# A change to a kernel

A Trainium2 kernel in raw Bass. Each change is traced through the code before it is run; then its result is given, and at the end why.

## The inputs

From the reference program:

~~~python
D_MODEL = 1024
BATCH = 1
SEQ = 256
DEPTH = 2
HEAD_DIM = 64
N_HEADS_DIFF = 4
N_HEADS_DIL = 6
N_HEADS_MOBA = 6
N_HEADS_MIX = N_HEADS_DIFF + N_HEADS_DIL + N_HEADS_MOBA
MIX_WIDTH = N_HEADS_MIX * HEAD_DIM
DIFF_HALF = HEAD_DIM // 2
ROPE_THETA = 500000.0
ROPE_FRACTION = 4
DILATED_PAIRS = ((128, 1), (512, 4), (2048, 16))
MOBA_BLOCK = 256
MOBA_TOPK = 3
MOBA_Q_CHUNK = 64
Q_BLOCK = 128
MEM_LEN = 256
N_HEADS_MEM = 4
MEM_WIDTH = N_HEADS_MEM * HEAD_DIM
D_FF = -(-(8 * D_MODEL) // (3 * 256)) * 256
EPS = 1e-6
kernel_name = "hymba_style_diff_dilated_moba_hybrid"
_drawn_inputs = setup_inputs
def setup_inputs(seed: int = 0) -> dict:
    key = jax.random.key(seed)
    ks = iter(jax.random.split(key, 40))
    def nrm(shape, scale):
        return jax.random.normal(next(ks), shape, dtype=jnp.float32) * scale
    def gain(shape):
        return 1.0 + nrm(shape, 0.02)
    L = DEPTH
    return {
        "x": nrm((BATCH, SEQ, D_MODEL), 1.0),
        "mem": nrm((BATCH, MEM_LEN, D_MODEL), 1.0),
        "positions": jnp.broadcast_to(jnp.arange(SEQ, dtype=jnp.int32)[None, :], (BATCH, SEQ)),
        "norm_mix": gain((L, D_MODEL)),
        "w_in": nrm((L, D_MODEL, 3 * MIX_WIDTH), D_MODEL ** -0.5),
        "qn_diff": gain((L, DIFF_HALF)),
        "kn_diff": gain((L, DIFF_HALF)),
        "lambda_q1": nrm((L, DIFF_HALF), 0.1),
        "lambda_k1": nrm((L, DIFF_HALF), 0.1),
        "lambda_q2": nrm((L, DIFF_HALF), 0.1),
        "lambda_k2": nrm((L, DIFF_HALF), 0.1),
        "subln_diff": gain((L, HEAD_DIM)),
        "qn_dil": gain((L, HEAD_DIM)),
        "kn_dil": gain((L, HEAD_DIM)),
        "qn_moba": gain((L, HEAD_DIM)),
        "kn_moba": gain((L, HEAD_DIM)),
        "w_out": nrm((L, MIX_WIDTH, D_MODEL), MIX_WIDTH ** -0.5),
        "norm_cross": gain((L, D_MODEL)),
        "norm_mem": gain((L, D_MODEL)),
        "w_mq": nrm((L, D_MODEL, MEM_WIDTH), D_MODEL ** -0.5),
        "w_mkv": nrm((L, D_MODEL, 2 * MEM_WIDTH), D_MODEL ** -0.5),
        "qn_mem": gain((L, HEAD_DIM)),
        "kn_mem": gain((L, HEAD_DIM)),
        "w_mo": nrm((L, MEM_WIDTH, D_MODEL), MEM_WIDTH ** -0.5),
        "norm_ffn": gain((L, D_MODEL)),
        "w_gate_up": nrm((L, D_MODEL, 2 * D_FF), D_MODEL ** -0.5),
        "w_down": nrm((L, D_FF, D_MODEL), D_FF ** -0.5),
    }
def setup_inputs(seed=0):
    import zlib
    import numpy as np
    out = dict(_drawn_inputs(seed))
    spreads = {}
    factors = {'norm_mix': 2.747,
     'qn_diff': 6.413,
     'kn_diff': 6.077,
     'lambda_q1': 8.0,
     'subln_diff': 4.376,
     'qn_dil': 8.0,
     'kn_dil': 8.0,
     'qn_moba': 8.0,
     'kn_moba': 8.0,
     'norm_cross': 8.0,
     'norm_mem': 8.0,
     'qn_mem': 8.0,
     'kn_mem': 8.0,
     'norm_ffn': 2.97}
    for name, (base, spread) in spreads.items():
        noise = np.random.default_rng([zlib.crc32(name.encode()), seed]).standard_normal(out[name].shape)
        drawn = base * np.exp(spread * noise) if base else spread * noise
        out[name] = __import__('jax').numpy.asarray(drawn.astype(out[name].dtype))
    for name, factor in factors.items():
        out[name] = (out[name] * factor).astype(out[name].dtype)
    return out
~~~

## The kernel

This version passes the check below. Parts that the changes do not touch are left out, as marked.

~~~python
import math
from contextlib import ExitStack
import numpy as np
import concourse.bass as bass
from concourse import mybir
P = 128
F32 = mybir.dt.float32
F32R = mybir.dt.float32r
I32 = mybir.dt.int32
ALU = mybir.AluOpType
ACT = mybir.ActivationFunctionType
AX_X = mybir.AxisListType.X
D = 1024
SEQ = 256
DEPTH = 2
HD = 64
HEADS = 16
DIFF, DIL, MOBA = 4, 6, 6
MEM_HEADS = 4
MEM_W = MEM_HEADS * HD
# ... lines 21 to 23 left out
T = SEQ // P
# ... lines 25 to 38 left out
SOFTMAXES = [(h, (h % 2) * HD + a * 32, 32) for h in range(DIFF) for a in range(2)]
SOFTMAXES += [(h, (h % 2) * HD, HD) for h in range(DIFF, HEADS)]
NS = len(SOFTMAXES)
# ... lines 42 to 49 left out
        self.sem, self.per_layer = sem, per_layer
    def at(self, layer, k):
        return layer * self.per_layer + k
def trunk(nc, x, mem, w, gains, consts, out):
    with ExitStack() as ctx:
        def sb(name, shape, dt=F32):
            return ctx.enter_context(nc.sbuf_tensor(name, shape, dt))
        def signal(name, per_layer=1):
            return Signal(ctx.enter_context(nc.semaphore(name)), per_layer)
# ... lines 59 to 63 left out
        both = sb("both", [P, 2, KC, SEQ], F32R)
        thi, tlo = both[:, 0], both[:, 1]
        mhi, mlo = (sb(n, [P, KC, SEQ], F32R) for n in ("mhi", "mlo"))
        qkv = sb("qkv", [P, T, 3 * D])
        qT_at = nc.sbuf_base
        qT = sb("qT", [P, KC, SEQ])
        kT = sb("kT", [P, KC, SEQ])
        hhi = nc.alloc_sbuf_tensor_at("hhi", [P, KC, SEQ], F32R, offset=qT_at)
        hlo = nc.alloc_sbuf_tensor_at("hlo", [P, KC, SEQ], F32R, offset=qT_at + 4 * KC * SEQ)
        sq = sb("sq", [P, T * D])
        prob = [sq[:, 512 * b:512 * b + 512] for b in range(4)]
# ... lines 75 to 77 left out
        kvm = sb("kvm", [P, T, 2 * MEM_W])
        kmT = sb("kmT", [P, 2, SEQ])
        qm = sb("qm", [P, T, MEM_W])
        qmT = sb("qmT", [P, 2, SEQ])
        om = sb("om", [P, T, MEM_W])
        ahi = [sb(f"ahi{b}", [P, SEQ], F32R) for b in range(2)]
        alo = [sb(f"alo{b}", [P, SEQ], F32R) for b in range(2)]
# ... lines 85 to 89 left out
        rs_diag = qkv[:, 1, 0:SEQ]
        rs_row = qkv[:, 1, SEQ:2 * SEQ]
        m_probT = [qkv[:, 0, 512 * i:512 * i + 512] for i in range(4)]
# ... lines 93 to 132 left out
        nm = sb("nm", [P, NS, T])
        zs = sb("zs", [P, NS, T])
        rz = sb("rz", [P, HEADS, T])
        lam_z = sb("lam_z", [P, 2, T])
        var_x = sb("var_x", [P, T])
        qscale = sb("qscale", [P, T, MEM_HEADS])
        ps = ctx.enter_context(nc.psum_tensor("ps", [P, 8, 512], F32))
        def banks(a, b):
            return ps[:, a:b, :].rearrange("p b n -> p (b n)")
        def quarter(a, q):
            t, h = divmod(q, 2)
# ... lines 144 to 202 left out
        pT_out = signal("pT_out", HEADS)
        pv = signal("pv", HEADS)
        o_read = signal("o_read", 1)
        kmT_ps, kmT_out = signal("kmT_ps", 1), signal("kmT_out", 1)
        qmT_ps, qmT_out = signal("qmT_ps", T), signal("qmT_out", T)
# ... lines 208 to 214 stand in the diff
        gu_done = signal("gu_done", FCH + 1)
        gate_done = signal("gate_done", FCH)
        silu_done = signal("silu_done", FCH)
        glu = signal("glu", FCH)
        act_hi = signal("act_hi", FCH)
# ... lines 220 to 225 left out
        dve_chain = signal("dve_chain")
        pool_chain = signal("pool_chain")
        def rotary(part, rot, scratch):
# ... lines 229 to 233 left out
            cos, sin = (tab[:, part, i, :, at:at + 2 * half].unsqueeze(2).to_broadcast((P, T, groups, 2 * half))
# ... lines 235 to 242 left out
        def raw_level(layer, u, pair=0):
# ... lines 244 to 249 left out
        def fill(u, pair=0):
            return u // RING + pair
        def used_before(layer, u, pair=0):
            return used[u % RING].at(layer, fill(u, pair))
        def used_after(layer, u, pair=0):
            return used[u % RING].at(layer, fill(u, pair) + 1)
        def row_gains(layer, u):
            if not U_MKV <= u < U_OUT:
                return [(slice(0, 2048 if u // 2 != U_MQ // 2 else 4 * MEM_W), None)]
            return [(slice(512 * k, 512 * k + 512), g_rows[:, layer, G_MEM, 4 * (u - U_MKV) + k:4 * (u - U_MKV) + k + 1])
                    for k in range(4)]
        def chunk_of_x(layer, b, q, k):
            t, h = divmod(q, 2)
# ... lines 263 to 276 left out
        def _(sp):
            x_in = x.rearrange("b (t p) d -> p (b t) d", p=P)
            def x_quarter(q):
                t, h = divmod(q, 2)
# ... lines 281 to 339 left out
        def _(pool):
            links = [0]
            def link(ins):
                links[0] += 1
                ins.then_inc(pool_chain.sem, 1)
                pool.wait_ge(pool_chain.sem, links[0])
            def angles():
# ... lines 347 to 353 left out
                for i, quarter in ((0, 0.25), (1, 0.0)):
                    ins = pool.tensor_scalar(turns[:, i], ang[:, i], 1.0 / (2.0 * math.pi), quarter, ALU.mult, ALU.add)
                link(ins)
                link(pool.tensor_scalar(turns, turns, magic, None, ALU.add))
                link(pool.tensor_scalar(turns, turns, -magic, None, ALU.add))
# ... lines 359 to 363 left out
                for n in range(len(TWO_PI)):
                    link(pool.tensor_tensor(flat, flat, two_pi[n], ALU.add))
                link(pool.tensor_scalar(ang[:, 0], ang[:, 0], math.pi / 2, None, ALU.add))
# ... lines 367 to 378 left out
            def norm_heads(y, gain, ready):
                link(pool.tensor_tensor(h_root[:], h_var[:], minus_half[:], ALU.pow))
                r = h_root[:].rearrange("p (t h) -> p t h", t=T).unsqueeze(3).to_broadcast((P, T, 4, HD))
                link(pool.tensor_tensor(y, y, r, ALU.mult))
                pool.tensor_tensor(y, y, gain.unsqueeze(1).unsqueeze(1).to_broadcast((P, T, 4, HD)), ALU.mult)\
# ... lines 384 to 436 left out
        def _(act):
# ... lines 438 to 440 left out
            def split_hi(layer, u, pair=0):
# ... lines 442 to 458 left out
                for cols, gain in row_gains(layer, u):
                    if gain is None:
                        ins = act.activation(whi[s][:, cols], raw[s][:, cols], ACT.Copy)
                    else:
                        ins = act.activation(whi[s][:, cols], raw[s][:, cols], ACT.Copy, scale=gain)
                ins.then_inc(hi_done[s].sem, 1)
            def x_hi(layer, b, q):
# ... lines 466 to 468 left out
                for k in range(4):
                    c, tok, gain = chunk_of_x(layer, b, q, k)
                    ins = act.activation(thi[:, c, tok], ps[:, X_BANKS[b][q], k * P:(k + 1) * P], ACT.Copy, scale=gain)
                ins.then_inc(t_hi.sem, 1)
            def mem_hi(q):
                act.wait_ge(m_ps.sem, q + 1)
                act.activation(quarter(mhi, q), bank_as_chunks(MEM_BANKS[q]), ACT.Copy).then_inc(m_hi.sem, 1)
            def squares_of_x(layer, n, t):
# ... lines 477 to 481 left out
                ins = act.activation(sq[:, t * D:(t + 1) * D], xs[:, t, :], ACT.Square,
                                     accum_out=ss[:, t:t + 1])
                if n == 1 or t == T - 1:
                    ins.then_inc(ss_done.sem, 1)
            for layer in range(DEPTH):
                if layer == 0:
# ... lines 488 to 494 left out
                    act.dma_start(small[:].rearrange("p l n -> p (l n)"),
                                  gains["small"].to_broadcast((P, DEPTH * N_SMALL))).then_inc(s_small.sem, 16)
# ... lines 497 to 502 left out
                def chunk_out(i, t):
# ... lines 504 to 510 left out
                    act.activation(qkv[:, t, 512 * c:512 * c + 512], ps[:, proj_bank(i, t), :], ACT.Copy,
                                   scale=rs[:, 0, t:t + 1]).then_inc(proj_out.sem, 1)
# ... lines 513 to 518 left out
                def qkT_out(e):
# ... lines 520 to 522 left out
                    if e % 2:
                        ins = act.activation(dst[:, j:j + 2, :].rearrange("p k n -> p (k n)"), ps[:, bank, :], ACT.Copy)
                    elif e == 0:
                        ins = act.activation(dst[:, j:j + 2, :].rearrange("p k n -> p (k n)"), ps[:, bank, :], ACT.Copy,
                                             scale=k_col[:, layer, 0:1])
                    else:
                        for n in range(2):
                            ins = act.activation(dst[:, j + n, :], ps[:, bank, SEQ * n:SEQ * n + SEQ], ACT.Copy,
                                                 scale=k_col[:, layer, 1 + n:2 + n])
                    ins.then_inc(qkT_act.sem, 1)
                def exps(n):
                    act.wait_ge(nmax.sem, nmax.at(layer, n + 1))
                    for t, (a, b) in enumerate(((0, P), (P, 3 * P))):
                        ins = act.activation(prob[n % 4][:, a:b], prob[n % 4][:, a:b], ACT.Exp,
                                             bias=nm[:, n, t:t + 1], scale=-1.0,
                                             accum_out=zs[:, n, t:t + 1])
                    ins.then_inc(probs.sem, 1)
                def probT_out(m):
# ... lines 541 to 543 left out
                    act.activation(probT[m % 3], ps[:, 2, 0:384], ACT.Copy).then_inc(pT_out.sem, 1)
                def square_sub():
                    act.wait_ge(o_read.sem, o_read.at(layer, 1))
                    act.activation(om[:], heads[:, :, 0:DIFF * HD], ACT.Square).then_inc(sub_sq.sem, 1)
                def square_keys():
                    act.wait_ge(reduced.sem, reduced.at(layer, 4))
                    act.activation(sqc[:, :, 0:MEM_W], kvm[:, :, 0:MEM_W], ACT.Square).then_inc(km_sq.sem, 1)
                def heads_hi(e):
# ... lines 552 to 555 left out
                    act.activation(hhi[:, H_CHUNKS[e]:H_CHUNKS[e] + 2, :].rearrange("p k n -> p (k n)"), ps[:, H_BANKS[e], :],
                                   ACT.Copy).then_inc(h_hi.sem, 1)
                def mkv_tile(t):
# ... lines 559 to 564 left out
                    act.activation(kvm[:, t, :], ps[:, MKV_BANKS[t], :], ACT.Copy, scale=mem_r[:, t:t + 1])\
                       .then_inc(mkv_out.sem, 1)
                for g in range(6, LAST + 1):
# ... lines 568 to 605 left out
                    if layer == 0 and g == MEM_SQ_AT:
                        act.wait_ge(s_mem.sem, 16)
                        act.wait_ge(ss_done.sem, 1)
                        for t in range(T):
                            ins = act.activation(sq[:, t * D:(t + 1) * D], mem_sb[:, t, :], ACT.Square,
                                                 accum_out=mem_ss[:, t:t + 1])
                        ins.then_inc(s_memss.sem, 1)
                    if layer == 0 and g == LAM_AT + 3:
                        act.wait_ge(s_lam.sem, 1)
                        act.activation(lam_exp[:], lam_dot[:], ACT.Exp).then_inc(s_lam.sem, 1)
                heads_hi(3)
                act.wait_ge(kmT_ps.sem, kmT_ps.at(layer, 1))
                act.activation(kmT[:].rearrange("p j n -> p (j n)"), ps[:, 3, :], ACT.Copy)\
# ... lines 619 to 624 left out
                def query_out(t):
# ... lines 626 to 629 left out
                    act.activation(qm[:, t, :], ps[:, QM_BANKS[t], 0:MEM_W], ACT.Copy).then_inc(mq_out.sem, 1)
                def queryT_out(t):
                    act.wait_ge(qmT_ps.sem, qmT_ps.at(layer, t + 1))
                    act.activation(qmT[:, :, t * P:(t + 1) * P], ps[:, MEM_T_BANKS[t], 0:SEQ].rearrange("p (j n) -> p j n", j=2),
                                   ACT.Copy).then_inc(qmT_out.sem, 1)
                def mem_exps(i):
                    t, j = divmod(i, 2)
# ... lines 637 to 649 stand in the diff
                queryT_out(0)
                x_hi(layer, X_CROSS, 3)
                mem_exps(0)
                mem_exps(1)
                query_out(1)
                act.wait_ge(m_pT_ps.sem, m_pT_ps.at(layer, 1))
                act.activation(m_probT[0], ps[:, M_PT_BANKS[0], :], ACT.Copy).then_inc(m_pT_act.sem, 1)
                queryT_out(1)
                split_hi(layer, U_MO)
# ... lines 659 to 672 stand in the diff
                    squares_of_x(layer, 2, t)
                split_hi(layer, U_FFN + 2)
                def small_step(pair, b):
                    act.wait_ge(used[(U_FFN + b) % RING].sem, used_after(layer, U_FFN + b, pair))
                    if not_first(pair):
                        act.wait_ge(gu_done.sem, gu_done.at(layer, pair * 2 + b - 1))
                    act.activation(small_gu[b], gu_banks(b, 1), ACT.Copy).then_inc(small_out.sem, 1)
# ... lines 680 to 703 left out
                def small_half(j):
# ... lines 705 to 709 left out
                    act.activation(small_gu[1][:, j, :], ps[:, 2 + j, 256:512], ACT.Copy).then_inc(small_out.sem, 1)
# ... lines 711 to 716 left out
        def _(dve):
            links = [0]
            def link(ins):
                links[0] += 1
                ins.then_inc(dve_chain.sem, 1)
                dve.wait_ge(dve_chain.sem, links[0])
# ... lines 723 to 732 left out
            def rsqrt(n):
                v, h, y, t = (a[:, 0:n] for a in (nv, nh, ny, nt))
                dve.tensor_scalar(h, v, -0.5, None, ALU.mult)
                link(dve.tensor_scalar(y.bitcast(I32), v.bitcast(I32), -0.5, 1597463007.0, ALU.mult, ALU.add))
                for _ in range(3):
                    link(dve.tensor_tensor(t, y, h, ALU.mult))
                    link(dve.tensor_tensor(t, t, y, ALU.mult))
                    link(dve.scalar_tensor_tensor(y, t, 1.5, y, ALU.add, ALU.mult))
            def minus_rsqrt(n, out):
                v, h, y, t = (a[:, 0:n] for a in (nv, nh, ny, nt))
                dve.tensor_scalar(h, v, 0.5, None, ALU.mult)
                link(dve.tensor_scalar(y.bitcast(I32), v.bitcast(I32), -0.5, 1597463007.0, ALU.mult, ALU.add))
                for step in range(3):
                    link(dve.tensor_tensor(t, y, h, ALU.mult))
                    link(dve.tensor_tensor(t, t, y, ALU.mult))
                    if step < 2:
                        link(dve.scalar_tensor_tensor(y, t, -1.5, y, ALU.add, ALU.mult))
                    else:
                        link(dve.scalar_tensor_tensor(out, t.rearrange("p (t g) -> p t g", t=T), -1.5,
                                                      y.rearrange("p (t g) -> p t g", t=T), ALU.add, ALU.mult))
            def mean_eps(dst, sums, width):
                link(dve.tensor_scalar(dst, sums, 1.0 / width, EPS, ALU.mult, ALU.add))
# ... lines 755 to 760 left out
            def ask_roots_of_x(layer, norm):
                dve.wait_ge(ss_done.sem, ss_done.at(layer, (1, None, 4)[norm]))
                ask_root(dve.tensor_scalar(nv[:, 0:T], ss[:], 1.0 / D, EPS, ALU.mult, ALU.add))
# ... lines 764 to 766 left out
            def x_lo(layer, b, q):
                dve.wait_ge(t_hi.sem, t_hi.at(layer, 4 * b + place_of_x(layer, b, q) + 1))
                for k in range(4):
                    c, tok, gain = chunk_of_x(layer, b, q, k)
                    ins = dve.scalar_tensor_tensor(tlo[:, c, tok], ps[:, X_BANKS[b][q], k * P:(k + 1) * P], gain,
                                                   thi[:, c, tok].bitcast(F32), ALU.mult, ALU.subtract)
# ... lines 773 to 779 left out
            def per_head(r, heads):
                return r.unsqueeze(3).to_broadcast((P, T, heads, HD))
            def add_to_x(layer, stage, t, bank, scale=None, columns=(0, 1)):
                for c in columns:
# ... lines 784 to 789 left out
                    if scale is None:
                        ins = dve.tensor_tensor(xs[:, t, cols], ps[:, bank(t, c), :], xs[:, t, cols], ALU.add)
                    else:
                        ins = dve.scalar_tensor_tensor(xs[:, t, cols], ps[:, bank(t, c), :], scale[:, t:t + 1],
                                                       xs[:, t, cols], ALU.mult, ALU.add)
                    ins.then_inc(x_new.sem, 1)
            def lambdas():
                dve.wait_ge(s_small.sem, 16)
                for i in range(2):
                    for l in range(DEPTH):
                        link(dve.tensor_tensor_reduce(nt[:, 0:32], lam_in[2 * i][:, l, :], lam_in[2 * i + 1][:, l, :],
                                                      1.0, 0.0, ALU.mult, ALU.add, lam_dot[:, i, l:l + 1]))
# ... lines 802 to 806 left out
            def lambda_ends():
                dve.wait_ge(s_lam.sem, 2)
                link(dve.tensor_tensor(neg_lam[:], lam_exp[:, 1, :], lam_exp[:, 0, :], ALU.subtract))
                for l in range(DEPTH):
                    ins = dve.tensor_scalar(neg_lam[:, l:l + 1], neg_lam[:, l:l + 1], -lam_init(l), None, ALU.add)
# ... lines 812 to 815 left out
            for layer in range(DEPTH):
                if layer == 0:
# ... lines 818 to 822 left out
                    for k in range(4):
# ... lines 824 to 826 left out
                        elif k == 2:
# ... lines 828 to 843 left out
                def reduce_squares(e):
# ... lines 845 to 847 left out
                    dve.tensor_reduce(g32[:, part, :, 0:512 // w], sqc[:].rearrange("p t (g w) -> p t g w", w=w), AX_X,
                                      ALU.add).then_inc(reduced.sem, 1)
# ... lines 850 to 872 left out
                def norm_k(half):
# ... lines 874 to 877 left out
                    if half == 0:
                        dve.tensor_scalar(v[:, :, 0:8], sums[:, :, 0:8], 1.0 / 32, EPS, ALU.mult, ALU.add)
                        two = sums[:, :, 8:16].rearrange("p t (g w) -> p t g w", w=2)
                        link(dve.tensor_tensor(v[:, :, 8:12], two[:, :, :, 0], two[:, :, :, 1], ALU.add))
# ... lines 882 to 887 left out
                    if half == 0:
                        z = y[:, :, 0:256].rearrange("p t (g w) -> p t g w", w=32)
                        dve.tensor_tensor(z, z, r[:, :, 0:8].unsqueeze(3).to_broadcast((P, T, 8, 32)), ALU.mult)
# ... lines 891 to 894 left out
                    dve.tensor_tensor(z, z, r.unsqueeze(3).to_broadcast((P, T, w, HD)), ALU.mult).then_inc(scaled.sem, 1)
                def rope_k(half):
                    dve.wait_ge(s_tab.sem, s_tab.at(layer, 1))
                    dve.wait_ge(scaled.sem, scaled.at(layer, 2 * half + 1))
                    for i, rot in enumerate(ROT[half]):
# ... lines 900 to 903 left out
                        ins = dve.tensor_tensor(v[:, :, :, hi], m[0][:, :, :, hi], m[1][:, :, :, lo], ALU.add)
# ... lines 905 to 918 left out
                def mask_max(n):
# ... lines 920 to 927 left out
                    for t, (a, b) in enumerate(((0, P), (P, 3 * P))):
                        scale = -float(rows) ** -0.5 if kind else q_root[:, t, n:n + 1]
                        ins = dve.tensor_tensor_reduce(prob[n % 4][:, a:b], ps[:, n % 2, a:b], masks[:, kind, a:b],
                                                       scale, -3.0 * NEG, ALU.add, ALU.min,
                                                       nm[:, n, t:t + 1])
                    ins.then_inc(nmax.sem, 1)
                def combine(h):
                    n = 2 * h
                    dve.wait_ge(probs.sem, probs.at(layer, n + 2))
                    link(dve.reciprocal(lam_z[:, 0, :], zs[:, n + 1, :]))
                    link(dve.scalar_tensor_tensor(lam_z[:, 1, :], lam_z[:, 0, :], neg_lam[:, layer:layer + 1],
                                                  zs[:, n, :], ALU.mult, ALU.mult))
                    p1, p2 = prob[n % 4], prob[(n + 1) % 4]
                    for t, (a, b) in enumerate(((0, P), (P, 3 * P))):
                        ins = dve.scalar_tensor_tensor(p1[:, a:b], p2[:, a:b], lam_z[:, 1, t:t + 1], p1[:, a:b],
                                                       ALU.mult, ALU.add)
                    ins.then_inc(combined.sem, 1)
                def diff_out():
                    dve.wait_ge(pv.sem, pv.at(layer, DIFF))
                    r = rz[:, 0:DIFF, :]
                    link(dve.reciprocal(r, zs[:, 0:2 * DIFF:2, :]))
# ... lines 949 to 951 left out
                def variance(squares, done):
                    dve.wait_ge(squares[0].sem, squares[0].at(layer, 1))
                    link(dve.tensor_reduce(h_sums[:], squares[1], AX_X, ALU.add))
                    dve.tensor_scalar(h_var[:], h_sums[:], 1.0 / HD, EPS, ALU.mult, ALU.add).then_inc(done.sem, 1)
                def sub_norm():
                    variance((sub_sq, by_head(om[:], DIFF)), sub_var)
                def divide(m):
                    n = m + DIFF
                    dve.wait_ge(probs.sem, probs.at(layer, n + 1))
                    link(dve.reciprocal(rz[:, m, :], zs[:, n, :]))
                    for t, (a, b) in enumerate(((0, P), (P, 3 * P))):
                        ins = dve.tensor_scalar(prob[n % 4][:, a:b], prob[n % 4][:, a:b], rz[:, m, t:t + 1], None, ALU.mult)
# ... lines 964 to 970 left out
                def add_out0(c, t):
# ... lines 972 to 976 left out
                    dve.tensor_tensor(xs[:, t, cols], ps[:, OUT0_BANKS[2 * c + t], :], xs[:, t, cols], ALU.add)\
                       .then_inc(out0_added.sem, 1)
                def mem_keys():
                    dve.wait_ge(heads_ready.sem, heads_ready.at(layer, 1))
                    variance((km_sq, by_head(sqc[:, :, 0:MEM_W], MEM_HEADS)), km_var)
                for g in range(6, LAST + 1):
# ... lines 983 to 1002 left out
                    if layer == 0 and g == MEM_ROOT_AT:
                        dve.wait_ge(s_memss.sem, 1)
                        ask_root(dve.tensor_scalar(nv[:, 0:T], mem_ss[:], 1.0 / D, EPS, ALU.mult, ALU.add))
# ... lines 1006 to 1032 left out
                def squares_of_second_tile():
                    dve.wait_ge(x_new.sem, x_new.at(layer, 4))
                    dve.tensor_tensor_reduce(sq[:, D:2 * D], xs[:, 1, :], xs[:, 1, :], 1.0, 0.0, ALU.mult, ALU.add, ss[:, 1:2])\
                       .then_inc(ss_done.sem, 1)
                def ask_q(t):
                    dve.wait_ge(ss_done.sem, ss_done.at(layer, t + 2))
                    dve.tensor_scalar(var_x[:, t:t + 1], ss[:, t:t + 1], EPS / D, EPS * EPS, ALU.mult, ALU.add)
                    dve.wait_ge(mq_out.sem, mq_out.at(layer, t + 1))
                    link(dve.tensor_tensor(om[:, t, :], qm[:, t, :], qm[:, t, :], ALU.mult))
                    link(dve.tensor_reduce(nh[:, 4 * t:4 * t + 4], om[:, t, :].rearrange("p (h d) -> p h d", d=HD), AX_X,
                                           ALU.add))
                    ask_root(dve.tensor_scalar(nv[:, 4 * t:4 * t + 4], nh[:, 4 * t:4 * t + 4], 1.0 / HD, var_x[:, t:t + 1],
                                               ALU.mult, ALU.add))
                def take_q(t):
                    take_root()
                    link(dve.tensor_scalar(qscale[:, t, :], ny[:, 4 * t:4 * t + 4], float(HD) ** -0.5, None, ALU.mult))
                def mem_max(i):
                    t, j = divmod(i, 2)
                    dve.wait_ge(m_scores.sem, m_scores.at(layer, i + 1))
                    link(dve.tensor_reduce(mx[:, j:j + 3:2, t], ps[:, i, :].rearrange("p (g n) -> p g n", g=2),
                                           AX_X, ALU.max))
                def mem_shift(i):
                    t, j = divmod(i, 2)
                    dve.scalar_tensor_tensor(nm[:, j:j + 3:2, t], mx[:, j:j + 3:2, t], -1.0,
                                             qscale[:, t, j:j + 3:2], ALU.mult, ALU.mult).then_inc(m_max.sem, 1)
# ... lines 1058 to 1080 stand in the diff
                    x_lo(layer, X_CROSS, q)
                split_lo(layer, U_MQ)
                add_out(1, (0,))
                split_lo(layer, U_MQ + 1)
                x_lo(layer, X_CROSS, 2)
                ask_q(0)
                add_out(1, (1,))
                mem_max(0)
                take_q(0)
                mem_shift(0)
                mem_max(1)
                mem_shift(1)
                x_lo(layer, X_CROSS, 3)
# ... lines 1094 to 1110 stand in the diff
                add_to_x(layer, 1, 1, lambda t, c: 2 * t + c, columns=(0,))
                x_lo(layer, X_FFN, FFN_ORDER[0])
                add_to_x(layer, 1, 1, lambda t, c: 2 * t + c, columns=(1,))
                for q in FFN_ORDER[1:]:
                    x_lo(layer, X_FFN, q)
# ... lines 1116 to 1123 left out
                dve.tensor_copy(rs_row, ps[:, 4, 0:SEQ]).then_inc(row_out.sem, 1)
                dve.wait_ge(row_out.sem, row_out.at(layer, 1))
                def gate_step(pair, b):
                    f = pair * 2 + b
                    dve.wait_ge(small_out.sem, small_out.at(layer, f + 1))
                    if last_chunk(pair, b):
                        dve.tensor_tensor(gu[1][:, 0, :], ps[:, 2, 0:256], small_gu[1][:, 0, :], ALU.add)\
                           .then_inc(gu_done.sem, 1)
                    else:
                        dve.tensor_tensor(gu[b], gu_banks(b, 0), small_gu[b], ALU.add).then_inc(gu_done.sem, 1)
# ... lines 1134 to 1137 left out
                def glu_step(pair, b):
                    f = pair * 2 + b
                    if last_chunk(pair, b):
                        dve.wait_ge(small_out.sem, small_out.at(layer, FCH + 1))
                        dve.tensor_tensor(gu[1][:, 1, :], ps[:, 3, 0:256], small_gu[1][:, 1, :], ALU.add)\
# ... lines 1143 to 1191 left out
        def _(pe):
            def build_x(layer, b, q):
                t, h = divmod(q, 2)
# ... lines 1195 to 1202 left out
            def products(layer, u, tiles, acc, chunks=4, k0=0, first=False, last=False, built=None, done=True, cols=512):
# ... lines 1204 to 1208 left out
                parts = [(thi, whi), (tlo, whi), (thi, wlo)]
                if 1 in tiles:
                    parts = [(thi, whi), (thi, wlo), (tlo, whi)]
                for part, (x_part, w_part) in enumerate(parts):
                    if x_part is tlo and built is not None:
# ... lines 1214 to 1232 left out
            for layer in range(DEPTH):
# ... lines 1234 to 1236 left out
                def piece(u, t, part, acc, k0, first, last, sources=(thi, tlo), split=None):
# ... lines 1238 to 1255 left out
                    for k in range(4):
# ... lines 1257 to 1260 left out
                        elif first_piece and k == 2:
                            pe.wait_ge(first_hi.sem, 1)
                        elif second and k < 3:
                            pe.wait_ge(second_hi.sem, k + 1)
                        elif first_piece or second:
# ... lines 1266 to 1331 left out
                def transpose_qk(e):
# ... lines 1333 to 1339 left out
                    for b in range(2):
                        if e == 3 and b == 0:
                            pe.wait_ge(nmax.sem, nmax.at(layer, 2 * HALF_DUO))
                        for j in range(2):
                            for t in range(T):
                                a = j * SEQ + t * P
# ... lines 1346 to 1348 left out
                def build_heads(e):
# ... lines 1350 to 1352 left out
                    elif e == 1:
                        pe.wait_ge(h_lo.sem, h_lo.at(layer, 1))
                    for k in range(2):
                        for t in range(T):
                            a = k * SEQ + t * P
# ... lines 1358 to 1360 left out
                def build_mem(q):
# ... lines 1362 to 1364 left out
                    t, h = divmod(q, 2)
# ... lines 1366 to 1369 left out
                def score(d):
                    if d:
                        pe.wait_ge(nmax.sem, nmax.at(layer, 2 * d))
                    for qa, qb, kb, a in ((0, P, P, 0), (P, 2 * P, 2 * P, P)):
                        for n in (2 * d, 2 * d + 1):
                            h, base, rows = SOFTMAXES[n]
                            q, k = qT[base:base + rows, h // 2, qa:qb], kT[base:base + rows, h // 2, 0:kb]
                            ins = pe.matmul(ps[:, n % 2, a:a + kb], q, k, start=True, stop=True)
                    ins.then_inc(scores.sem, 1)
                def transpose_p(m):
# ... lines 1380 to 1386 left out
                    for b in range(3):
                        ins = pe.transpose(ps[:, 2, b * P:(b + 1) * P], prob[n % 4][:, b * P:(b + 1) * P], ident)
# ... lines 1389 to 1403 left out
                def weigh_v_duo(m):
# ... lines 1405 to 1411 left out
                    bank, a = H_BANKS[m // 4], SEQ * (m // 2 % 2)
                    for key, first in ((0, 0), (1, P)):
                        for i in range(2):
                            v = qkv[:, key, 2 * D + (m + i) * HD:2 * D + (m + i + 1) * HD]
                            p = probT[(m + i) % 3][:, 2 * P * key:2 * P * key + SEQ - first]
                            ins = pe.matmul(ps[i * HD:(i + 1) * HD, bank, a + first:a + SEQ], v, p,
# ... lines 1418 to 1420 left out
                for g in range(LAST + 1):
# ... lines 1422 to 1459 left out
                    elif g < FILLERS + 3 * len(OUT1_EARLY):
# ... lines 1461 to 1467 left out
                for j in range(2):
                    for t in range(T):
                        a = j * SEQ + t * P
                        ins = pe.transpose(ps[:, 3, a:a + P], kvm[:, t, j * P:(j + 1) * P], ident)
# ... lines 1472 to 1479 left out
                def transpose_pair(src, t, bank, col, sig):
                    for j in range(2):
                        ins = pe.transpose(ps[:, bank, col + j * P:col + (j + 1) * P], src[:, t, j * P:(j + 1) * P], ident)
                    ins.then_inc(sig.sem, 1)
                def query(t, h):
                    ins = products(layer, U_MQ + h, (t,), lambda t, _: ps[:, QM_BANKS[t], 0:MEM_W], k0=4 * h,
                                   first=h == 0, last=h == 1, done=False, cols=MEM_W,
                                   built=(t_hi, t_lo, 4 * X_CROSS + 2 * t + h + 1))
                    if t == 1:
                        ins.then_inc(used[(U_MQ + h) % RING].sem, 1)
                    elif h == 1:
# ... lines 1491 to 1504 stand in the diff
                        pe.wait_ge(m_pT_act.sem, m_pT_act.at(layer, 1))
# ... lines 1506 to 1526 stand in the diff
                    s = U_MO % RING
                    final = (1, 2)[t]
                    if t == 0:
                        pe.wait_ge(hi_done[s].sem, hi_done[s].at(layer, fill(U_MO) + 1))
                    pe.wait_ge(om_hi.sem, om_hi.at(layer, t + 1))
                    tok = slice(t * P, (t + 1) * P)
                    for c in columns:
                        for part in parts:
                            x_part, w_part = ((thi, whi), (thi, wlo), (tlo, whi))[part]
                            if t == c == 0 and part == 1:
                                pe.wait_ge(lo_done[s].sem, lo_done[s].at(layer, fill(U_MO) + 1))
                            if c == 0 and part == 2:
                                pe.wait_ge(om_lo.sem, om_lo.at(layer, t + 1))
                            for k in range(2):
                                a = k * D + 512 * c
                                ins = pe.matmul(mo_acc(t, c), x_part[:, 4 + k, tok], w_part[s][:, a:a + 512],
# ... lines 1543 to 1557 left out
                transpose_pair(qm, 0, MEM_T_BANKS[0], 0, qmT_ps)
                out1_half(1, 1, 1, 1, (1,))
                out1_half(1, 1, 2, 1)
                pe.wait_ge(kmT_out.sem, kmT_out.at(layer, 1))
                mem_score(0)
                build_x(layer, X_CROSS, 3)
                for h in range(2):
                    query(1, h)
                mem_transpose_p(0)
# ... lines 1567 to 1584 stand in the diff
                output(0, (1,), (1,))
                output(1, (0,), (0, 1, 2))
                build_x(layer, X_FFN, 0)
                output(1, (1,), (0,))
                build_x(layer, X_FFN, 2)
                build_x(layer, X_FFN, 1)
                output(1, (1,), (1, 2))
                def gate_up(pair, b):
                    s = (U_FFN + b) % RING
# ... lines 1594 to 1613 left out
                    for part, chunks in steps if b == 0 else ((part, range(KC)) for part in range(3)):
# ... lines 1615 to 1620 left out
                        w_part, x_part = ((whi, thi), (wlo, thi), (whi, tlo))[part]
# ... lines 1622 to 1632 left out
                def down(pair, b, first=False, last=False):
# ... lines 1634 to 1637 left out
                    for t in range(T):
                        for c in range(2):
                            a = b * D + c * 512
                            acc = ps[:, 4 + 2 * c + t, :]
                            tok = slice(t * P, (t + 1) * P)
                            if last and layer + 1 < DEPTH and t == c == 1:
                                build_x(layer + 1, X_MIX, 0)
                            pe.matmul(acc, ahi[b][:, tok], whi[s][:, a:a + 512], start=first, stop=False)
                            pe.matmul(acc, ahi[b][:, tok], wlo[s][:, a:a + 512], start=False, stop=False)
                            ins = pe.matmul(acc, alo[b][:, tok], whi[s][:, a:a + 512], start=False, stop=last)
# ... lines 1648 to 1652 left out
                pe.matmul(ps[:, 4, 0:SEQ], ones[:], rs_diag, start=True, stop=True).then_inc(row_ps.sem, 1)
# ... lines 1654 to 1698 left out
MEM_T_BANKS = (5, 7)
# ... lines 1700 to 1729 left out
def mask_table():
    q = np.arange(SEQ)[:, None]
    k = np.arange(SEQ)[None, :]
# ... lines 1733 to 1785 left out
~~~

## The check

Each version is built for the chip and then run in the instruction-level simulator with its race detector on. The run must end, and the outputs must be finite and agree with the reference within bounds. A version can fail by a data race, a semaphore race, a deadlock, NaN or inf, wrong values, a read of memory that it has not written, or a refusal by the build. The simulator fills memory that was never written with NaN and refuses most reads of bytes that still belong to an earlier tile. The race detector takes semaphore waits and drains, with what follows from them, as order. Queue order serves between TensorE's matmuls and transposes, except in the row-tile case below; on another engine it does not order a compute instruction's write after an earlier compute instruction's read, whatever the distance. It also counts as data races, when nothing orders them, two engines on one PSUM bank and 32-partition quadrant, reads included; two matmuls from different row tiles of one tiling mode into one bank and quadrant; and two Pool instructions in which different Q7 cores both read or both write the same 16 partitions, the cores being counted from each operand's start partition. A wait on an engine's compute instruction covers its earlier compute instructions. Most reads of SBUF or PSUM bytes last written under another tensor's name are refused, padding included.

## Change 1, to the kernel above

~~~diff
--- before.py
+++ after.py
@@ -208,7 +208,7 @@
         m_scores, m_max, m_probs = (signal(n, 4) for n in ("m_scores", "m_max", "m_probs"))
         m_pT_act, m_pT_dve = signal("m_pT_act", 1), signal("m_pT_dve", 3)
         m_pT_ps, m_pv = (signal(n, 4) for n in ("m_pT_ps", "m_pv"))
-        om_ready, omT_ps, om_hi, om_lo = (signal(n, T) for n in ("om_ready", "omT_ps", "om_hi", "om_lo"))
+        om_ready, omT_ps, om_scaled, om_hi, om_lo = (signal(n, T) for n in ("om_ready", "omT_ps", "om_scaled", "om_hi", "om_lo"))
         diag_ready, row_ps, row_out = (signal(n, 1) for n in ("diag_ready", "row_ps", "row_out"))
         gate_half = signal("gate_half")
         small_out = signal("small_out", FCH + 1)
@@ -637,13 +637,9 @@
                     act.wait_ge(m_max.sem, m_max.at(layer, i + 1))
                     for g in (j, j + 2):
                         a = 256 * (g // 2)
-                        if t == 0:
-                            ins = act.activation(prob[i][:, a:a + 256], ps[:, i, a:a + 256], ACT.Exp,
-                                                 bias=nm[:, g, t:t + 1], scale=qscale[:, t, g:g + 1],
-                                                 accum_out=zs[:, g, t:t + 1])
-                        else:
-                            ins = act.activation(prob[i][:, a:a + 256], ps[:, i, a:a + 256], ACT.Exp,
-                                                 bias=nm[:, g, t:t + 1], scale=qscale[:, t, g:g + 1])
+                        ins = act.activation(prob[i][:, a:a + 256], ps[:, i, a:a + 256], ACT.Exp,
+                                             bias=nm[:, g, t:t + 1], scale=qscale[:, t, g:g + 1],
+                                             accum_out=zs[:, g, t:t + 1])
                     ins.then_inc(m_probs.sem, 1)
                 x_hi(layer, X_CROSS, 2)
                 query_out(0)
@@ -659,14 +655,14 @@
                 mem_exps(2)
                 mem_exps(3)
                 def heads_of_memory_hi(t):
-                    act.wait_ge(omT_ps.sem, omT_ps.at(layer, t + 1))
+                    act.wait_ge(om_scaled.sem, om_scaled.at(layer, t + 1))
                     act.activation(thi[:, 4:6, t * P:(t + 1) * P],
-                                   ps[:, MEM_T_BANKS[t], SEQ:2 * SEQ].rearrange("p (j n) -> p j n", j=2), ACT.Copy)\
+                                   ps[:, MEM_T_BANKS[t], 0:SEQ].rearrange("p (j n) -> p j n", j=2), ACT.Copy)\
                         .then_inc(om_hi.sem, 1)
                 heads_of_memory_hi(0)
                 split_hi(layer, U_FFN)
+                heads_of_memory_hi(1)
                 split_hi(layer, U_FFN + 1)
-                heads_of_memory_hi(1)
                 for q in FFN_ORDER:
                     x_hi(layer, X_FFN, q)
                 for t in range(T):
@@ -1058,23 +1054,22 @@
                 def mem_probT(i):
                     dve.wait_ge(m_pT_ps.sem, m_pT_ps.at(layer, i + 1))
                     dve.tensor_copy(m_probT[i], ps[:, M_PT_BANKS[i], :]).then_inc(m_pT_dve.sem, 1)
-                def mem_sums(i):
-                    t, j = divmod(i, 2)
-                    dve.wait_ge(m_probs.sem, m_probs.at(layer, i + 1))
-                    link(dve.tensor_reduce(zs[:, j:j + 3:2, t], prob[i].rearrange("p (g n) -> p g n", g=2), AX_X,
-                                           ALU.add))
-                def mem_out(t):
+                def mem_rz(t):
                     dve.wait_ge(m_probs.sem, m_probs.at(layer, 2 * t + 2))
                     link(dve.reciprocal(rz[:, 0:MEM_HEADS, t], zs[:, 0:MEM_HEADS, t]))
+                    dve.tensor_copy(om[:, t, :].rearrange("p (h d) -> p h d", d=HD),
+                                    rz[:, 0:MEM_HEADS, t].unsqueeze(2).to_broadcast((P, MEM_HEADS, HD))).then_inc(om_ready.sem, 1)
+                def mem_rz_rows(t):
+                    dve.wait_ge(omT_ps.sem, omT_ps.at(layer, t + 1))
+                    link(dve.tensor_copy(om[:, t, :], ps[:, MEM_T_BANKS[t], SEQ:2 * SEQ]))
+                def mem_out(t):
                     dve.wait_ge(m_pv.sem, m_pv.at(layer, 2 * t + 2))
-                    dve.tensor_tensor(om[:, t, :].rearrange("p (h d) -> p h d", d=HD),
-                                      ps[:, MEM_T_BANKS[t], 0:MEM_W].rearrange("p (h d) -> p h d", d=HD),
-                                      rz[:, 0:MEM_HEADS, t].unsqueeze(2).to_broadcast((P, MEM_HEADS, HD)), ALU.mult)\
-                       .then_inc(om_ready.sem, 1)
+                    heads_of_t = ps[:, MEM_T_BANKS[t], 0:SEQ]
+                    dve.tensor_tensor(heads_of_t, heads_of_t, om[:, t, :], ALU.mult).then_inc(om_scaled.sem, 1)
                 def mem_lo(t):
                     dve.wait_ge(om_hi.sem, om_hi.at(layer, t + 1))
                     tok = slice(t * P, (t + 1) * P)
-                    dve.tensor_tensor(tlo[:, 4:6, tok], ps[:, MEM_T_BANKS[t], SEQ:2 * SEQ].rearrange("p (j n) -> p j n", j=2),
+                    dve.tensor_tensor(tlo[:, 4:6, tok], ps[:, MEM_T_BANKS[t], 0:SEQ].rearrange("p (j n) -> p j n", j=2),
                                       thi[:, 4:6, tok].bitcast(F32), ALU.subtract).then_inc(om_lo.sem, 1)
                 add_out(0, (0, 1))
                 for q in range(2):
@@ -1094,17 +1089,19 @@
                 squares_of_second_tile()
                 ask_q(1)
                 mem_probT(1)
+                mem_rz(0)
                 mem_max(2)
                 take_q(1)
                 mem_shift(2)
                 mem_max(3)
                 mem_shift(3)
+                mem_rz_rows(0)
                 mem_out(0)
                 mem_probT(2)
                 mem_lo(0)
                 mem_probT(3)
-                mem_sums(2)
-                mem_sums(3)
+                mem_rz(1)
+                mem_rz_rows(1)
                 mem_out(1)
                 mem_lo(1)
                 add_to_x(layer, 1, 0, lambda t, c: 2 * t + c)
@@ -1491,14 +1488,13 @@
                         ins.then_inc(mq_sum.sem, 1)
                 def mem_score(t):
                     pe.wait_ge(qmT_out.sem, qmT_out.at(layer, t + 1))
-                    for j in range(2):
-                        for i in (2 * t, 2 * t + 1):
-                            base = (i % 2) * HD
+                    for i in (2 * t, 2 * t + 1):
+                        base = (i % 2) * HD
+                        for j in range(2):
                             ins = pe.matmul(ps[:, i, 256 * j:256 * j + 256],
                                             qmT[base:base + HD, j, t * P:(t + 1) * P], kmT[base:base + HD, j, :],
                                             start=True, stop=True)
-                            if j == 1:
-                                ins.then_inc(m_scores.sem, 1)
+                        ins.then_inc(m_scores.sem, 1)
                 def mem_transpose_p(i):
                     pe.wait_ge(m_probs.sem, m_probs.at(layer, i + 1))
                     if i == 2:
@@ -1506,21 +1502,20 @@
                     for a in range(0, 512, P):
                         ins = pe.transpose(ps[:, M_PT_BANKS[i], a:a + P], prob[i][:, a:a + P], ident)
                     ins.then_inc(m_pT_ps.sem, 1)
-                def mem_weigh_v(i, pairs=(0, 1)):
-                    if i == 0 and pairs[0] == 0:
+                def mem_weigh_v_duo(t):
+                    if t == 0:
                         pe.wait_ge(m_pT_act.sem, m_pT_act.at(layer, 1))
-                    elif i:
-                        pe.wait_ge(m_pT_dve.sem, m_pT_dve.at(layer, i))
-                    t = i // 2
-                    for pair in pairs:
-                        g = i % 2 + 2 * pair
+                    pe.wait_ge(m_pT_dve.sem, m_pT_dve.at(layer, 2 * t + 1))
+                    for j in range(2):
                         for k in range(T):
-                            a = (g // 2) * 256 + k * P
-                            ins = pe.matmul(ps[:, MEM_T_BANKS[t], g * HD:(g + 1) * HD], m_probT[i][:, a:a + P],
-                                            kvm[:, k, MEM_W + g * HD:MEM_W + (g + 1) * HD],
-                                            start=(k == 0), stop=(k == T - 1))
-                    if pairs[-1]:
-                        ins.then_inc(m_pv.sem, 1)
+                            for i in range(2):
+                                g = 2 * j + i
+                                v = kvm[:, k, MEM_W + g * HD:MEM_W + (g + 1) * HD]
+                                ins = pe.matmul(ps[i * HD:(i + 1) * HD, MEM_T_BANKS[t], j * P:(j + 1) * P], v,
+                                                m_probT[2 * t + i][:, 256 * j + k * P:256 * j + (k + 1) * P],
+                                                start=(k == 0), stop=(k == T - 1))
+                                if j == k == 1:
+                                    ins.then_inc(m_pv.sem, 1)
                 def mo_acc(t, c):
                     return ps[:, 2 * t + c, :]
                 def output(t, columns, parts):
@@ -1567,18 +1562,15 @@
                 mem_transpose_p(1)
                 pe.wait_ge(mq_out.sem, mq_out.at(layer, 2))
                 transpose_pair(qm, 1, MEM_T_BANKS[1], 0, qmT_ps)
-                mem_weigh_v(0, (0,))
                 mem_score(1)
-                mem_weigh_v(0, (1,))
-                mem_weigh_v(1)
+                pe.wait_ge(om_ready.sem, om_ready.at(layer, 1))
+                transpose_pair(om, 0, MEM_T_BANKS[0], SEQ, omT_ps)
+                mem_weigh_v_duo(0)
                 warm_up(3, M_PT_BANKS[0])
                 mem_transpose_p(2)
-                pe.wait_ge(om_ready.sem, om_ready.at(layer, 1))
-                transpose_pair(om, 0, MEM_T_BANKS[0], SEQ, omT_ps)
                 mem_transpose_p(3)
                 output(0, (0, 1), (0, 2))
-                mem_weigh_v(2)
-                mem_weigh_v(3)
+                mem_weigh_v_duo(1)
                 output(0, (0,), (1,))
                 pe.wait_ge(om_ready.sem, om_ready.at(layer, 2))
                 transpose_pair(om, 1, MEM_T_BANKS[1], SEQ, omT_ps)
~~~

### Trace

1. The hunks, in order.
- 208: new semaphore `om_scaled`, T = 2 per layer.
- 637: `mem_exps` writes `zs[:, g, t]` through `accum_out` for both t.
- 659: `heads_of_memory_hi` waits on `om_scaled` and reads columns 0:256 of `MEM_T_BANKS[t]` (banks 5, 7); one call moves up.
- 1058: `mem_sums` goes. `mem_rz` writes the broadcast `rz` into `om[:, t]`, `mem_rz_rows` copies PSUM columns 256:512 into `om[:, t]`, `mem_out` multiplies PSUM columns 0:256 in place, `mem_lo` reads 0:256.
- 1094: new VectorE order.
- 1491: `mem_score` loops i outside, j inside; banks 2t, 2t+1.
- 1506: `mem_weigh_v_duo` swaps the operands, output on partitions `i*64` of bank 5 or 7.
- 1567: new TensorE order; the transpose of `om[:, 0]` now precedes the weighing.

2. Semaphore counts per layer. `m_scores`: one increment per i, 4. `m_pv`: `j == k == 1` holds for i = 0 and 1, twice per t, 4; `mem_out` waits for 2 and 4. `om_ready` (`mem_rz`), `omT_ps`, `om_scaled`, `om_hi`, `om_lo`: 2 each. Each has one incrementing engine, and the counts match the declarations.

3. Is there a cycle? `mem_rz(0)` needs `m_probs` 2, from `mem_exps(1)`, early on ScalarE. It follows `mem_probT(1)` (`m_pT_ps` 2) and precedes `mem_max(2)`. TensorE issues `mem_score(1)` before its wait on `om_ready` 1, so `mem_max(2)` is fed. `mem_weigh_v_duo(0)` needs `m_pT_dve` 1, given by `mem_probT(1)`. `mem_out(0)` precedes `mem_probT(2)`; TensorE gives `omT_ps` 1 and `m_pv` 2 before `mem_transpose_p(2)`. `output(0, (0, 1), (0, 2))` needs `om_hi` 1 and `om_lo` 1: ScalarE reaches `heads_of_memory_hi(0)` after `mem_exps(3)`, and `mem_lo(0)` follows `mem_probT(2)`, whose transposes are already issued. For t = 1, `om_ready` 2 needs `m_probs` 4. No cycle shows.

4. `mem_score` and row tiles. i even uses partitions 0:64 and bank 2t, i odd partitions 64:128 and bank 2t+1. Each bank is written by one row tile, as before. The increment follows the second matmul of the bank, so `mem_max(i)` reads a finished bank. Columns are disjoint and each matmul is a whole group.

5. Accumulation in `mem_weigh_v_duo`. Order for j = 0: (k0,i0) start, (k0,i1) start, (k1,i0), (k1,i1); then the same for j = 1. The Trainium skill, "PSUM — Partial Sum Buffer", states that a first matmul clears bits only in the quadrants it writes. i = 0 writes quadrants 0 and 1, i = 1 quadrants 2 and 3, so the open groups do not disturb each other. The j = 0 groups are closed before j = 1 starts. For t = 1 the `om` transposes come after the weighing and clear bits only, with no group open. All have K = 128, so one row tile.

6. Values. `prob[2t+i]` holds head `g = i + 2*pair` at columns 256·pair; its transpose puts key tile k at `256*j + k*P`. `v` is [128 keys, 64] of head 2j+i; the result is [64 dims, 128 tokens] at partitions i·64, columns j·128. This is feature j·128 + i·64 + d, head 2j+i, the layout `thi[:, 4:6]` took before. The transposed `om[:, t, j*P:(j+1)*P]` puts `rz` of head 2j + p//64 at partition p, column j·128 + token. The factors line up. The softmax sums now come from `accum_out` for t = 1, covered by `m_probs` 4.

7. Legality of `mem_out`. `dve.tensor_tensor(heads_of_t, heads_of_t, om[:, t, :], ALU.mult)` has one PSUM tensor input, one SBUF input and an fp32 PSUM output, all [128, 256]. The same page allows one PSUM tensor input and 4-byte writes.

8. Bank 5, t = 0. TensorE writes: the `om` transposes (increment `omT_ps` 1), then at once the eight matmuls of `mem_weigh_v_duo(0)`, after waits on `m_pT_act` 1 and `m_pT_dve` 1. VectorE reads in `mem_rz_rows(0)`: `dve.wait_ge(omT_ps.sem, omT_ps.at(layer, t + 1))`, then `tensor_copy(om[:, t, :], ps[:, MEM_T_BANKS[t], SEQ:2 * SEQ])`. Is that read ordered with the eight matmuls into columns 0:256 of the same bank?
- Read after matmuls: VectorE's earlier waits are `m_pT_ps` 2, `m_scores` 4 and `omT_ps` 1, all incremented by TensorE instructions issued before the weighing. The wait on `m_pv` 2 stands in `mem_out(0)`, after the copy. `take_q(1)` waits on a root that derives from `ask_q(1)`, not from the weighing. `mem_shift` has no wait.
- Matmuls after read: `m_pT_dve` 1 comes from `mem_probT(1)`, before the copy in VectorE's stream; `m_pT_act` 1 comes from a ScalarE copy after `m_pT_ps` 1. Neither follows `mem_rz_rows(0)`.
The copy covers all 128 partitions and the matmuls cover all four quadrants. The check counts two engines on one bank and quadrant as a race whatever the columns. Nothing orders the pair: a bank conflict on bank 5 in layer 0.

9. Bank 7, t = 1. `mem_weigh_v_duo(1)` precedes the transposes in TensorE's queue, so `omT_ps` 2 covers it, and `mem_rz_rows(1)` is ordered. The earlier ScalarE read `queryT_out(1)` is covered by `qmT_out` 2 in `mem_score(1)`. This tile is clean.

10. `om` reuse. `mem_rz(t)` overwrites `om[:, t]`, last read by the linked `tensor_reduce` of `ask_q(t)`; the link orders it. `mem_rz_rows(t)` overwrites it after `omT_ps` t+1, which the second transpose increments, so both reads are done. Its link orders the read in `mem_out`. The next layer's `square_sub` write lies far behind ScalarE's wait on `om_scaled` 2.

11. Chain on the scaled bank. `mem_out` increments `om_scaled`, ScalarE reads and increments `om_hi`, `mem_lo` waits on `om_hi`. The three accesses are serial. ScalarE formerly waited on `omT_ps` before writing `thi[:, 4:6]`; `om_scaled` t+1 follows `omT_ps` t+1 through `mem_rz_rows`, so that order survives.

12. Waits lost with `mem_sums`: `m_probs` 3 and 4. `mem_rz(1)` waits on `m_probs` 4 at the same place. The writes of `zs[:, g, 1]` by ScalarE follow `m_max`, which VectorE gives after its earlier reads of `zs`. The body of `warm_up` and the value of `M_PT_BANKS` are left out and are not judged.

13. Weighing. Counts, values, operand rules and the absence of a cycle hold. The one fault found is in step 8: the VectorE read of bank 5 in `mem_rz_rows(0)` and the TensorE writes of `mem_weigh_v_duo(0)` have no order in either direction on any schedule. The race detector is expected to report a PSUM bank conflict in the first layer.

Verdict before the run: it fails with a data race (chance of passing: 6 in 100).

### Result

The version failed with a data race.

~~~text
PsumBankConflict: PSUM bank conflict (core 0): DVE READ(ps) and the earlier PE WRITE(ps) both use PSUM bank 5, partitions 0-31, and nothing orders them: the earlier instruction is PE instruction #732 and engine DVE is only synchronized with PE instructions through #725.
Prior Instruction I-3650 :  PE Matmult out=[dt.float32@ps_set+2688:[[4096, 64], [1, 128]]] in=[dt.float32@qkv_set+384:[[6144, 128], [1, 128]], dt.float32@kvm_set+896:[[1024, 128], [1, 64]]] start_tensor_calc=False stop_tensor_calc=True tile_size=(128, 64) tile_position=(0, 0)  update:S[m_pv]++1
Current Instruction I-1848 : DVE TensorCopy wait:S[omT_ps]>=1 out=[dt.float32@om_set:[[512, 128], [1, 256]]] in=[dt.float32@ps_set+2816:[[4096, 128], [1, 256]]]  update:S[dve_chain]++1
~~~

## Trying a fix

Step 8 found this fault: I-1848, waiting on `omT_ps` 1, is the copy in `mem_rz_rows(0)`, ordered only through PE #725; I-3650, PE #732, belongs to `mem_weigh_v_duo(0)` in bank 5. Weighing before the `om` transposes makes `omT_ps` 1 cover both, as step 9 finds for bank 7.

~~~diff
--- before.py
+++ after.py
@@ -1564,7 +1564,7 @@
                 transpose_pair(qm, 1, MEM_T_BANKS[1], 0, qmT_ps)
                 mem_score(1)
+                mem_weigh_v_duo(0)
                 pe.wait_ge(om_ready.sem, om_ready.at(layer, 1))
                 transpose_pair(om, 0, MEM_T_BANKS[0], SEQ, omT_ps)
-                mem_weigh_v_duo(0)
                 warm_up(3, M_PT_BANKS[0])
                 mem_transpose_p(2)
~~~

The copy's wait on `omT_ps` 1 now covers the eight matmuls, and no TensorE write to bank 5 follows until `output` has waited for later reads. All counts stay. `mem_weigh_v_duo(0)` needs `m_pT_dve` 1 from `mem_probT(1)`, which precedes `mem_rz(0)`, so no cycle appears. The transposes clear bits only after the groups close. The remaining risk is a second bank conflict resting on left-out bank tables or on `warm_up`. Chance of passing: 88 in 100.

The patched version passed the check.

The pass confirms that, with `mem_weigh_v_duo(0)` ahead of the `om` transposes, the wait on `omT_ps` 1 orders the copy after both; the patched version was not run on a chip. The patch cures the fault and adds no wait. It gives up the early transposes of tile 0, and with them any overlap of `mem_rz_rows(0)` with that weighing. Bank 7 already had this order. That no later bank 5 write intrudes rested partly on left-out lines.

## Why change 1 failed

The Trainium skill, "PSUM — Partial Sum Buffer", gives the rule: two engines on one bank and quadrant need an order, even on disjoint columns. Before the change `om_ready` followed the wait on `m_pv` in `mem_out`, so the weighing had finished before the transposes and every read behind `omT_ps`.

A chip could be harmed: that page reports a collision error and wrong read data when such accesses overlap (not run).

The trace in hindsight. Step 8 decided it: it named the copy, the matmuls and the bank, and the message reports that pair.

Step 8 rested on the left-out `take_root` for its remark on `take_q(1)`, and its list of earlier waits omitted ScalarE signals such as `m_probs` 2. The message settles both, since VectorE was synchronized with TensorE only up to the `om` transposes. Step 12 left `warm_up` and `M_PT_BANKS` open; the patched version keeps those lines, so the simulator finds no fault there. Step 9 holds as written: the patched version leaves the order of tile 1 alone and passes.

To carry over. When a change moves a TensorE write ahead of other matmuls into the same PSUM bank, check that each VectorE or ScalarE access to that bank, read or write, is ordered with every one of those matmuls that writes a 32-partition quadrant it touches, not only with its own producer; disjoint columns give no protection.
